# Reworked tail of the trunk (final expert sum, last normalisation, gated residual and output stores split over vector, gpsimd, scalar and sync engines), and one shared semaphore for two early row loads

A Trainium2 kernel in raw Bass, reviewed for correctness before it was run.

## The reference

~~~python
import math
import jax, jax.numpy as jnp
from jax import lax
import numpy as np
D_MODEL = 1024
BATCH = 1
SEQ = 256
DEPTH = 2
N_MIXERS = 2
N_EVEN = (DEPTH + 1) // 2
N_ODD = DEPTH // 2
N_MOD = 6
POOL_WINDOWS = (2, 4, 8, 16)
N_POOL_GROUPS = len(POOL_WINDOWS)
POOL_GROUP_DIM = D_MODEL // N_POOL_GROUPS
N_HEADS = 8
HEAD_DIM = D_MODEL // (2 * N_HEADS)
V_HEAD_DIM = 2 * HEAD_DIM
LAMBDA_VEC_INIT_STD = 0.1
N_BUCKETS = 32
MAX_DISTANCE = 128
Q_BLOCK = 128
D_FF = ((8 * D_MODEL // 3 + 255) // 256) * 256
N_EXPERTS = 8
TOP_K = 2
D_FF_EXPERT = 7 * D_MODEL // 2
EPS = 1e-6
kernel_name = "hybrid_pool_diffattn_moe_trunk"
def rms_norm(x, g):
    xf = x.astype(jnp.float32)
    y = xf * lax.rsqrt(jnp.mean(xf * xf, axis=-1, keepdims=True) + EPS)
    return (y * g.astype(jnp.float32)).astype(x.dtype)
def pool_mixer(h, w_grp, scale):
    B, S, D = h.shape
    hf = h.reshape(B, S, N_POOL_GROUPS, POOL_GROUP_DIM).astype(jnp.float32)
    cs = jnp.cumsum(hf, axis=1)
    count = jnp.arange(1, S + 1, dtype=jnp.float32)
    outs = []
    for g, w in enumerate(POOL_WINDOWS):
        csg = cs[:, :, g]
        lag = jnp.pad(csg, ((0, 0), (w, 0), (0, 0)))[:, :S]
        mean = (csg - lag) / jnp.minimum(count, float(w))[None, :, None]
        outs.append(mean - hf[:, :, g])
    pooled = jnp.stack(outs, axis=2).astype(h.dtype)
    mixed = jnp.einsum('bsgc,gce->bsge', pooled, w_grp)
    return mixed.reshape(B, S, D) * scale
def rel_bucket(q_pos, k_pos):
    n = jnp.maximum(q_pos[:, None] - k_pos[None, :], 0)
    max_exact = N_BUCKETS // 2
    nf = jnp.maximum(n, 1).astype(jnp.float32)
    large = max_exact + (jnp.log(nf / max_exact) / math.log(MAX_DISTANCE / max_exact)
                         * (N_BUCKETS - max_exact)).astype(jnp.int32)
    large = jnp.minimum(large, N_BUCKETS - 1)
    return jnp.where(n < max_exact, n, large)
def diff_attention(h, w_qkv, w_o, subln_g, lam_vecs, rel_bias, lambda_init):
    B, S, D = h.shape
    q, k, v = jnp.split(h @ w_qkv, 3, axis=-1)
    q = q.reshape(B, S, N_HEADS, 2, HEAD_DIM) * (HEAD_DIM ** -0.5)
    k = k.reshape(B, S, N_HEADS, 2, HEAD_DIM)
    v = v.reshape(B, S, N_HEADS, V_HEAD_DIM)
    lv = lam_vecs.astype(jnp.float32)
    lam = jnp.exp(jnp.sum(lv[0] * lv[1])) - jnp.exp(jnp.sum(lv[2] * lv[3])) + lambda_init
    n_blk = S // Q_BLOCK
    q_blocks = q.reshape(B, n_blk, Q_BLOCK, N_HEADS, 2, HEAD_DIM).transpose(1, 0, 2, 3, 4, 5)
    k_pos = jnp.arange(S)
    def attend(args):
        q_blk, blk = args
        q_pos = blk * Q_BLOCK + jnp.arange(Q_BLOCK)
        bias = rel_bias[rel_bucket(q_pos, k_pos)].astype(jnp.float32).transpose(2, 0, 1)
        s = jnp.einsum('bqhcd,bkhcd->bhcqk', q_blk, k).astype(jnp.float32) + bias[None, :, None]
        s = jnp.where(k_pos[None, :] <= q_pos[:, None], s, -jnp.inf)
        p = jax.nn.softmax(s, axis=-1)
        a = p[:, :, 0] - lam * p[:, :, 1]
        return jnp.einsum('bhqk,bkhe->bqhe', a.astype(v.dtype), v)
    o = lax.map(attend, (q_blocks, jnp.arange(n_blk)))
    o = o.transpose(1, 0, 2, 3, 4).reshape(B, S, N_HEADS, V_HEAD_DIM)
    o = rms_norm(o, subln_g) * (1.0 - lambda_init)
    return o.reshape(B, S, D) @ w_o
def swiglu(t, w_gu, w_down):
    g, u = jnp.split(t @ w_gu, 2, axis=-1)
    return (jax.nn.silu(g) * u) @ w_down
def moe_swiglu(h, w_router, w_gu, w_down):
    B, S, D = h.shape
    t = h.reshape(-1, D)
    logits = (t @ w_router).astype(jnp.float32)
    top_val, top_idx = lax.top_k(logits, TOP_K)
    top_w = jax.nn.softmax(top_val, axis=-1)
    gates = jnp.sum(jax.nn.one_hot(top_idx, N_EXPERTS, dtype=jnp.float32) * top_w[..., None], axis=1)
    out = jnp.zeros_like(t)
    for e in range(N_EXPERTS):
        out = out + gates[:, e:e + 1].astype(t.dtype) * swiglu(t, w_gu[e], w_down[e])
    return out.reshape(B, S, D)
def setup_inputs(seed: int = 0) -> dict:
    key = jax.random.key(seed)
    ks = jax.random.split(key, 17)
    f32 = jnp.float32
    D = D_MODEL
    nrm = lambda k, shape, fan_in: jax.random.normal(k, shape, f32) * (fan_in ** -0.5)
    return {
        "x": jax.random.normal(ks[0], (BATCH, SEQ, D), f32),
        "c": jax.random.normal(ks[1], (BATCH, D), f32),
        "w_mod": nrm(ks[2], (DEPTH, D, N_MOD * D), D) * 0.5,
        "b_mod": 0.01 * jax.random.normal(ks[3], (DEPTH, N_MOD * D), f32),
        "norm_g": 1.0 + 0.05 * jax.random.normal(ks[4], (DEPTH, 4, D), f32),
        "pool_w": nrm(ks[5], (N_EVEN, N_POOL_GROUPS, POOL_GROUP_DIM, POOL_GROUP_DIM), POOL_GROUP_DIM),
        "pool_scale": 1.0 + 0.1 * jax.random.normal(ks[6], (N_EVEN, D), f32),
        "w_qkv": nrm(ks[7], (N_ODD, D, 3 * D), D),
        "w_o": nrm(ks[8], (N_ODD, D, D), D),
        "subln_g": 1.0 + 0.05 * jax.random.normal(ks[9], (N_ODD, V_HEAD_DIM), f32),
        "lambda_vecs": LAMBDA_VEC_INIT_STD * jax.random.normal(ks[10], (N_ODD, 4, HEAD_DIM), f32),
        "rel_bias": 0.5 * jax.random.normal(ks[11], (N_BUCKETS, N_HEADS), f32),
        "ffn_w_gu": nrm(ks[12], (N_EVEN, D, 2 * D_FF), D),
        "ffn_w_down": nrm(ks[13], (N_EVEN, D_FF, D), D_FF),
        "w_router": nrm(ks[14], (N_ODD, D, N_EXPERTS), D),
        "moe_w_gu": nrm(ks[15], (N_ODD, N_EXPERTS, D, 2 * D_FF_EXPERT), D),
        "moe_w_down": nrm(ks[16], (N_ODD, N_EXPERTS, D_FF_EXPERT, D), D_FF_EXPERT),
    }
def reference(x, c, w_mod, b_mod, norm_g, pool_w, pool_scale, w_qkv, w_o, subln_g,
              lambda_vecs, rel_bias, ffn_w_gu, ffn_w_down, w_router, moe_w_gu, moe_w_down):
    mod_all = jnp.einsum('bd,lde->lbe', jax.nn.silu(c), w_mod) + b_mod[:, None]
    for i in range(DEPTH):
        j = i // 2
        shift1, scale1, gate1, shift2, scale2, gate2 = jnp.split(mod_all[i], N_MOD, axis=-1)
        h = rms_norm(x, norm_g[i, 0]) * (1.0 + scale1[:, None]) + shift1[:, None]
        if i % N_MIXERS == 0:
            y = pool_mixer(h, pool_w[j], pool_scale[j])
        else:
            lambda_init = 0.8 - 0.6 * math.exp(-0.3 * i)
            y = diff_attention(h, w_qkv[j], w_o[j], subln_g[j], lambda_vecs[j], rel_bias, lambda_init)
        x = x + gate1[:, None] * rms_norm(y, norm_g[i, 1])
        h = rms_norm(x, norm_g[i, 2]) * (1.0 + scale2[:, None]) + shift2[:, None]
        if i % 2 == 0:
            y = swiglu(h, ffn_w_gu[j], ffn_w_down[j])
        else:
            y = moe_swiglu(h, w_router[j], moe_w_gu[j], moe_w_down[j])
        x = x + gate2[:, None] * rms_norm(y, norm_g[i, 3])
    return x
_drawn_inputs = setup_inputs
def setup_inputs(seed=0):
    import zlib
    import numpy as np
    out = dict(_drawn_inputs(seed))
    spreads = {}
    factors = {}
    for name, (base, spread) in spreads.items():
        noise = np.random.default_rng([zlib.crc32(name.encode()), seed]).standard_normal(out[name].shape)
        drawn = base * np.exp(spread * noise) if base else spread * noise
        out[name] = __import__('jax').numpy.asarray(drawn.astype(out[name].dtype))
    for name, factor in factors.items():
        out[name] = (out[name] * factor).astype(out[name].dtype)
    return out
~~~

## The kernel before

This version passed the check below.

Parts that the change does not touch are left out, as marked.

~~~python
import math
from contextlib import ExitStack
import numpy as np
import concourse.bass as bass
from concourse import mybir
from concourse.alu_op_type import AluOpType as ALU
ACT = mybir.ActivationFunctionType
AX_X = mybir.AxisListType.X
F32 = mybir.dt.float32
F32R = mybir.dt.float32r
BF16 = mybir.dt.bfloat16
I32 = mybir.dt.int32
U32 = mybir.dt.uint32
P = 128
D = 1024
S = 256
T = S // P
KC = D // P
EPS = 1e-6
N_MOD = 6
WINDOWS = (2, 4, 8, 16)
NH = 8
HD = 64
N_BUCKETS = 32
MAX_DISTANCE = 128
FF = 2816
NE = 8
FE = 3584
LAMBDA_INIT = 0.8 - 0.6 * math.exp(-0.3 * 1)
NEG = -3.0e38
RAW = 6
SPL = 3
UNIT = 2048
FC = 256
NCF = FF // FC
FCE = 1792
NCE = FE // FCE
UNIT_E = FCE
RING = 16
HEAD_ORDER = (1, 0, 4, 3)
HEAD = [(1, 0), (1, 1), (1, 2), (1, 3), (0, 0), (0, 1), (2, 0), (0, 2), (2, 1), (0, 3), (2, 2), (2, 3),
        (4, 0), (4, 1), (4, 2), (4, 3), (3, 0), (3, 1), (3, 2), (3, 3)]
HEAD_BANK = {1: 7, 0: 0, 4: 2, 3: 3}
WIDE = 6
def summed(r):
    return sum(g != 2 for g, _ in HEAD[:r + 1])
FFN_MODS = [[], [(1, 0, 0), (1, 0, 1)], [(1, 0, 2), (1, 0, 3)], [(1, 1, 0), (1, 1, 1)], [(1, 1, 2), (1, 1, 3)],
            [(0, 5, 0), (0, 5, 1)], [(0, 5, 2), (0, 5, 3)], [(1, 2, 0), (1, 2, 1)], [(1, 2, 2), (1, 2, 3), (1, 3, 0)],
            [(1, 3, 1), (1, 3, 2), (1, 3, 3)]]
QKV_MODS = [[], [(1, 4, 0), (1, 4, 1)], [(1, 4, 2), (1, 4, 3)], [(1, 5, 0), (1, 5, 1)], [(1, 5, 2), (1, 5, 3)], []]
QKV_ORDER = (4, 0, 1, 2, 3, 5)
R_FFN, Q_FFN = len(HEAD), 0
# ... lines 53 to 56 left out
HT_PARTS = KC
EDGE = max(WINDOWS)
MIX_ORDER = (1, 0)
BAND = P + EDGE
# ... lines 61 to 66 left out
FFN_STEPS, R_LAST_DOWN, Q_LAST_DOWN, N_QKV_MODS = ffn_steps()
R_QKV, Q_QKV = R_LAST_DOWN + 1, Q_LAST_DOWN + 1
R_GROUP = [R_QKV + 2 * g + sum(len(m) for m in QKV_MODS[:g]) for g in range(6)]
R_WO, Q_WO = R_GROUP[5] + 2, Q_QKV + 12
R_MOE, Q_MOE = R_WO + 4, Q_WO + 4
PRE = 16
STEP = 24
EXPERT_UNITS = STEP * NCE
CAP = 96
ROUNDS = 3
GROUPS = CAP // 32
BLOCKS = FCE // P
PIECES = UNIT_E // 256
QUARTER = FCE // 4
assert EXPERT_UNITS % RING == 0 and CAP % 32 == 0
ROW = [[0, 1, 2, 3, 4, 5], [6, 0, 1, 2, 3, 4]]
ROW_ORDER = [[2, 5], [3, 2, 4, 5]]
ROW_BANK = [[None, None, 0, None, None, 2], [None, None, 0, 2, 6, 6]]
ROW_GAIN = {2: 1, 4: 2, 5: 3}
# ... lines 86 to 88 left out
IN_HALVES = [6, 7, 8, 12, 13, 14, 15]
Y2, X3 = (10, 12), (11, 13)
SCATTER_BANK = ((2, 3, 4, 5), (0, 1, 6, 7))
# ... lines 92 to 127 left out
def build_trunk(nc, x, c, w_mod, b_mod, norm_g, pool_w, pool_scale, w_qkv, w_o, subln_g, lambda_vecs,
                rel_bias, ffn_w_gu, ffn_w_down, w_router, moe_w_gu, moe_w_down,
                consts_in, pool_in, onehot_in, out):
    bias_dram = nc.dram_tensor("bias_by_distance", (NH, S + P), F32, kind="Internal").ap()
    bias_rows = nc.dram_tensor("bias_by_query", (P, NH, S + P), F32, kind="Internal").ap()
    h_dram = nc.dram_tensor("expert_input", (S, D), F32, kind="Internal").ap()
    choice_dram = [nc.dram_tensor(f"choice{i}", (P, 2 * T), F32, kind="Internal").ap() for i in range(ROUNDS)]
    acc_dram = [nc.dram_tensor(f"expert_sum{i}", (S + P, D), F32, kind="Internal").ap() for i in range(ROUNDS)]
    with ExitStack() as ctx:
        def sb(name, shape, dt=F32):
            return ctx.enter_context(nc.sbuf_tensor(name, shape, dt))
        def sem(name):
            return ctx.enter_context(nc.semaphore(name))
        def early(name, shape, dt=F32):
            return before_experts.enter_context(nc.sbuf_tensor(name, shape, dt))
        sb("pad0", [P, 32])
        raw = sb("raw", [P, RAW, UNIT])
        with ExitStack() as at_first:
            ring_w = at_first.enter_context(nc.sbuf_tensor("ring_w", [P, 2 * SPL, UNIT], F32))
# ... lines 147 to 150 left out
        with ExitStack() as at_first:
            turned_in = at_first.enter_context(nc.sbuf_tensor("turned_in", [P, D], F32))
            turned_act = at_first.enter_context(nc.sbuf_tensor("turned_act", [P, 2, GROUPS * QUARTER], F32))
        thi = sb("thi", [P, UNIT], F32R)
        tlo = sb("tlo", [P, UNIT], F32R)
        with ExitStack() as at_first:
            act_in = at_first.enter_context(nc.sbuf_tensor("act_in", [P, GROUPS * QUARTER], F32))
# ... lines 158 to 261 left out
        ps = ctx.enter_context(nc.psum_tensor("ps", [P, 8, 512], F32))
        def bank(b, n=512):
            return ps[:, b, 0:n]
        VALUE_BANK = (5, 5, 5, 5, 5, 6, 7, 5)
# ... lines 266 to 275 left out
        def tile_out(j, b, c0, n):
            return ps[32 * j:32 * j + 32, b, c0:c0 + n]
        def scattered_ps(t, half):
            b0, b1 = SCATTER_BANK[t][2 * half:2 * half + 2]
            return ps[:, b0:b1 + 1, 0:256]
        def by_quarter(x):
            return x.rearrange("p (q d) -> p q d", q=2)
        def gate_up_ps(up):
# ... lines 284 to 296 left out
        unit_done = sem("unit_done")
        unit_used = sem("unit_used")
        x_loaded = sem("x_loaded")
        c_loaded = sem("c_loaded")
        consts_loaded = sem("consts_loaded")
        more_consts_loaded = sem("more_consts_loaded")
        pool_loaded = [sem(f"pool_loaded{i}") for i in range(2)]
        small_loaded = sem("small_loaded")
        lam_loaded = sem("lam_loaded")
        pool_placed = sem("pool_placed")
        subln_loaded = sem("subln_loaded")
        wr_loaded = sem("wr_loaded")
        scale_loaded = sem("scale_loaded")
        gain_loaded = [sem(f"gain_loaded{i}") for i in range(2)]
        bmod_loaded = [sem(f"bmod_loaded{i}") for i in range(4)]
        first_gain_loaded = sem("first_gain_loaded")
        wide_ps = sem("wide_ps")
        wide_ready = sem("wide_ready")
        head_copied = sem("head_copied")
        first_hi = sem("first_hi")
        first_lo = sem("first_lo")
        mcol_loaded = sem("mcol_loaded")
        cols_ps = sem("cols_ps")
        cols_ready = sem("cols_ready")
        col_ps = sem("col_ps")
        col_step = sem("col_step")
        col_ready = sem("col_ready")
        m1_ps = sem("m1_ps")
# ... lines 325 to 409 left out
        y_two = sem("y_two")
        g_ps = sem("g_ps")
        g_hi = sem("g_hi")
        g_lo = sem("g_lo")
        g_turned = sem("g_turned")
        e_sg = sem("e_sg")
        e_act = sem("e_act")
        e_turned = sem("e_turned")
        y_ps = sem("y_ps")
        y_left = sem("y_left")
        y_right = sem("y_right")
        out_ready = sem("out_ready")
        stored_half = sem("stored_half")
        scat_ps = sem("scat_ps")
        scat_done = sem("scat_done")
        sum_done = sem("sum_done")
        stored = sem("stored")
        ring_loaded = [raw_loaded[(R_MOE + i) % RAW] for i in range(RAW)] + slot_loaded
        def loads_at(m):
            i = m % RING
            return 16 * (m // RING + 1) + (raw_loads(R_MOE + i) - 32 if i < RAW else 32 * (i < RAW + WIDE))
        block = ctx.enter_context(nc.Block())
        @block.sync
        def _(sp):
            def load(r, rounds, halves):
                if 3 <= r < RAW + WIDE:
                    _, landed, n = head_slot(r - 3)
                    sp.wait_ge(landed, n)
                if RAW + WIDE <= r < R_FFN + RAW:
                    u = r - RAW - WIDE if r < 2 * RAW + WIDE else r - RAW
                    if HEAD[u][0] == 2:
                        sp.wait_ge(gate_done, u + 1 - summed(u))
                    else:
                        sp.wait_ge(head_done, summed(u))
                if r >= R_FFN + RAW:
                    sp.wait_ge(unit_done, finished(r - RAW))
                dst, landed, _ = head_slot(r)
                for view, src in halves(dst):
                    sp.dma_start(view, src).then_inc(landed, 16)
            def mod_unit(l, g, pair):
                def halves(dst):
                    for kk in range(2):
                        yield (dst[:, kk * D:(kk + 1) * D],
                               w_mod[l].rearrange("(p k) f -> p k f", k=KC)[:, pair * 2 + kk, g * D:(g + 1) * D])
                return halves
            def gu_unit(w, width, chunk, kh):
                def halves(dst):
                    v = dst.rearrange("p (k g j) -> p k g j", k=4, g=2)
                    src = w.rearrange("(k p) f -> p k f", p=P)
# ... lines 459 to 461 left out
            def down_unit(w, chunk):
                def halves(dst):
                    for j in range(2):
                        yield dst[:, j * D:(j + 1) * D], w[bass.ds((chunk * 2 + j) * P, P), :]
                return halves
            def col_unit(w, col, kh):
                def halves(dst):
                    v = dst.rearrange("p (k j) -> p k j", k=4)
                    src = w.rearrange("(k p) f -> p k f", p=P)
                    for i in range(2):
                        yield v[:, 2 * i:2 * i + 2, :], src[:, kh * 4 + 2 * i:kh * 4 + 2 * i + 2, col:col + 512]
                return halves
            sp.dma_start(silu_c[:, :], c.rearrange("a (p k) -> (a p) k", k=KC)).then_inc(c_loaded, 16)
            for r, (g, pair) in enumerate(HEAD):
                load(r, 0, mod_unit(0, g, pair))
                if r == 1:
                    sp.dma_start(pool_band, pool_in.rearrange("p (g s) -> p g s", g=4)).then_inc(pool_loaded[0], 16)
                    sp.dma_start(xs[:, :, :], x[0].rearrange("(t p) d -> p t d", p=P)).then_inc(x_loaded, 16)
                if r == 3:
                    sp.dma_start(poolw, pool_w[0].rearrange("g (c p) e -> p g c e", p=P)).then_inc(pool_loaded[1], 16)
            w_gu, w_dn = ffn_w_gu[0], ffn_w_down[0]
            load(R_FFN, 0, gu_unit(w_gu, FF, 0, 0))
# ... lines 484 to 498 left out
            def experts(ps_no):
                u0 = ps_no * NE * EXPERT_UNITS
                def unit(m, e, later, last, src):
                    i = m % RING
                    if ps_no == 0 and m < RING and not last:
                        if i < RAW:
                            sp.wait_ge(unit_done, finished(R_MOE + i - RAW))
                        elif i == RAW:
                            sp.wait_ge(unit_used, Q_WO + 1)
                        elif i < RAW + 1 + 2 * SPL:
                            sp.wait_ge(unit_used, Q_WO + 2 + (i - RAW - 1) // 2)
                        elif i == RAW + 1 + 2 * SPL:
                            sp.wait_ge(gated, 2 * T + 2)
                        elif i == RAW + 2 + 2 * SPL:
                            sp.wait_ge(h_ready, 4 * T)
                        else:
                            sp.wait_ge(lg_ps, 2)
                    if ps_no or m >= RING or later:
                        sp.wait_ge(unit_used, Q_MOE + u0 + m - RING + 1 + EXPERT_UNITS * e)
                    sp.dma_start(ring[i], src).then_inc(ring_loaded[i], 16)
                def gate_up(e, c, m, at, later, last):
                    if ps_no == 0 and isinstance(e, int) and e == 0:
# ... lines 521 to 546 left out
                        expert(e, False)
                over = None
                if ps_no == 0:
                    sp.wait_ge(route_ready, 1)
                    over = sp.value_load(flag[0:1, 0:1], min_val=0, max_val=1)
                expert(NE - 1, True)
                return over
            over = experts(0)
            with sp.If(over > 0):
                for ps_no in range(1, ROUNDS):
                    experts(ps_no)
            rows_out = out[0].rearrange("(t p) d -> p t d", p=P)
            sp.wait_ge(out_ready, 2)
            sp.dma_start(rows_out[:, 0, :], xs[:, 0, :]).then_inc(stored, 16)
            sp.wait_ge(out_ready, 3)
            sp.dma_start(rows_out[:, 1, 0:512], xs[:, 1, 0:512]).then_inc(stored, 16)
            sp.wait_ge(stored, 16 * 2)
            sp.wait_ge(stored_half, 16)
        @block.gpsimd
        def _(pool):
            pool.dma_start(mcol[0:6 * KC, :], b_mod[0, :].rearrange("(r j) -> r j", j=P)).then_inc(mcol_loaded, 16)
            for i in range(3):
                pool.dma_start(mcol[(6 + i) * KC:(7 + i) * KC, :],
                               norm_g[i // 2, 2 * (i % 2), :].rearrange("(r j) -> r j", j=P)).then_inc(mcol_loaded, 16)
            pool.dma_start(consts[:, 0:2, :], consts_in[:, 0:2 * P].rearrange("p (i s) -> p i s", i=2)).then_inc(consts_loaded, 16)
            pool.dma_start(relb, rel_bias).then_inc(small_loaded, 16)
            pool.dma_start(onehot, onehot_in).then_inc(small_loaded, 16)
            pool.dma_start(wide_src[:, 0:D], pool_scale[0:1, :]).then_inc(scale_loaded, 16)
            pool.dma_start(wide_src[:, D:2 * D], norm_g[0, 1:2, :]).then_inc(first_gain_loaded, 16)
            pool.memset(rows[:, 2, :], 0.0).then_inc(rows_zeroed, 1)
            pool.wait_ge(rows_zeroed, 1)
            pool.dma_start(rows[0:1, 2, :], b_mod[0:1, 2 * D:3 * D]).then_inc(bmod_loaded[0], 16)
            pool.memset(bias_row[:, S:S + P], NEG).then_inc(dist_ready, 1)
            pool.memset(minus_half[:, :], -0.5).then_inc(half_ready, 1)
            pool.memset(rows[:, 5, :], 0.0).then_inc(rows_zeroed, 1)
            pool.memset(zeros[:, :], 0.0).then_inc(zeros_ready, 1)
            pool.wait_ge(rows_zeroed, 2)
            pool.dma_start(rows[0:1, 5, :], b_mod[0:1, 5 * D:6 * D]).then_inc(bmod_loaded[1], 16)
            def next_gain(i, before):
                pool.wait_ge(row_done, done_rank(*before))
                pool.dma_start(gain[:, i % 2, :], norm_g[i // 4, i % 4, :].partition_broadcast(P)).then_inc(gain_loaded[i % 2], 16)
            def inverse_roots(i, col):
                for t in range(T):
                    cc = 4 * i + col + t
                    pool.wait_ge(ss_ready, cc + 1)
                    if cc in IN_HALVES:
                        pool.tensor_scalar(ss[:, cc:cc + 1], ss[:, cc:cc + 1], ss_half[:, cc - Y1[0]:cc - Y1[0] + 1], EPS,
# ... lines 594 to 641 left out
            pool.wait_ge(o_ps, NH)
            pool.dma_start(gain[:, 0, :], norm_g[1, 2, :].partition_broadcast(P)).then_inc(gain_loaded[0], 16)
            next_gain(7, (1, 2))
            pool.wait_ge(unit_done, finished(R_WO + 3))
# ... lines 646 to 648 left out
            pool.tensor_copy(wr_wide[:, :, 0:NE], wr[:, :, :]).then_inc(moe_cleared, 1)
            pool.memset(moe_out, 0.0).then_inc(moe_cleared, 1)
            pool.wait_ge(moe_cleared, 3)
            for acc in acc_dram:
                pool.dma_start(acc[0:S, :].rearrange("(t p) d -> p t d", p=P), moe_out).then_inc(acc_cleared, 16)
                pool.dma_start(acc[S:S + P, :], moe_out[:, 0, :]).then_inc(acc_cleared, 16)
            inverse_roots(2, 2)
            inverse_roots(3, 0)
            pool.wait_ge(h_ready, 4 * T)
            pool.dma_start(h_dram.rearrange("(t p) d -> p t d", p=P), hs[:, :, :]).then_inc(h_stored, 16)
            pool.wait_ge(h_stored, 16)
            pool.wait_ge(acc_cleared, 32 * ROUNDS)
            def experts(ps_no):
# ... lines 662 to 701 left out
                scatter(NE - 2)
                pool.wait_ge(scattered, 16 * GROUPS * (b0 + NE - 1))
                dst = moe_out
                if ps_no:
                    pool.wait_ge(g_turned, j0 + NE - 1)
                    dst = hs[:, :, :]
                pool.dma_start(dst, acc_dram[ps_no][0:S, :].rearrange("(t p) d -> p t d", p=P)).then_inc(acc_loaded, 16)
                return over
            over = experts(0)
            with pool.If(over > 0):
                for ps_no in range(1, ROUNDS):
                    experts(ps_no)
            inverse_roots(3, 2)
        @block.scalar
        def _(act):
            def high(r, q, rounds=0, qo=0):
                act.wait_ge(raw_loaded[r % RAW], raw_loads(r) + 32 * rounds)
                if q >= SPL - 1:
                    act.wait_ge(unit_used, max(q - SPL + 1, 1) + qo)
                act.activation(whi[:, q % SPL, :], raw[:, r % RAW, :], ACT.Copy).then_inc(hi_ready, 1)
            def square_x(i, t):
                if i == 0:
                    act.wait_ge(x_loaded, 16)
                else:
                    act.wait_ge(x_done, T * (i - 1) + t + 1)
                act.activation(ysb[:, t, :], xs[:, t, :], ACT.Square, scale=D ** -0.5,
                               accum_out=ss[:, 4 * i + t:4 * i + t + 1]).then_inc(ss_ready, 1)
            def normalize_tile(i, t):
                act.wait_ge(rstd_ready, 4 * i + t + 1)
                act.activation(hs[:, t, :], xs[:, t, :], ACT.Copy, scale=rstd[:, 4 * i + t:4 * i + t + 1]).then_inc(h_ready, 1)
            def square_mixed(t):
                i = MIX_ORDER.index(t)
                act.wait_ge(mix_ps, i + 1)
                act.activation(hs[:, t, :].rearrange("p (h d) -> p h d", h=2), ps[:, 4 + 2 * t:6 + 2 * t, :],
                               ACT.Square, scale=D ** -0.5, accum_out=ss[:, 2 + i:3 + i]).then_inc(ss_ready, 1)
            def head_sum(g):
                act.wait_ge(head_done, 4 * HEAD_ORDER.index(g) + 4)
# ... lines 739 to 747 left out
            act.wait_ge(dist_ps, 1)
            act.activation(bias_row[:, 0:S], ps[0:NH, 5, 0:S], ACT.Copy, scale=HD ** 0.5).then_inc(dist_ready, 1)
            def copy_wide(i, b, dst):
                act.wait_ge(wide_ps, i + 1)
                act.copy(dst.rearrange("p (h d) -> p h d", h=2), ps[:, b:b + 2, :]).then_inc(wide_ready, 1)
            for t in range(T):
                square_x(0, t)
# ... lines 755 to 759 left out
            for b in range(4):
                act.wait_ge(pooled_ps, b + 1)
                for k in (2 * b, 2 * b + 1):
                    act.activation(pooled_t[:, k, :], ps[:, 4 + b, (k % 2) * S:(k % 2) * S + S], ACT.Copy,
                                   scale=modc[:, 0, k:k + 1]).then_inc(pooled_ready, 1)
            copy_wide(1, 1, gain[:, 1, :])
            square_mixed(1)
# ... lines 767 to 776 left out
            def first_high(k):
                u, kk = divmod(k, 4)
                act.wait_ge(raw_loaded[(R_FFN + u) % RAW], raw_loads(R_FFN + u))
                part = slice(512 * kk, 512 * kk + 512)
                act.activation(whi[:, u, part], raw[:, (R_FFN + u) % RAW, part], ACT.Copy).then_inc(hi_ready if kk == 3 else first_hi, 1)
            def high_shifted(k):
                act.wait_ge(ht_v, k + 1)
# ... lines 784 to 806 left out
            def modulate_tile(t, b):
                act.wait_ge(ht_ps, 4 + 2 * t + b + 1)
                for k0 in (4 * b, 4 * b + 2):
                    for k in (k0, k0 + 1):
                        act.activation(hv3[:, k, t * P:t * P + P], ps[:, 4 + 2 * t + b, (k % 4) * P:(k % 4) * P + P], ACT.Identity,
                                       scale=modc[:, 0, k:k + 1], bias=modc[:, 1, k:k + 1]).then_inc(ht_v, 1)
                    act.wait_ge(ht_v, KC + 8 * t + k0 + 2)
                    act.activation(thi3[:, k0:k0 + 2, t * P:t * P + P], hv3[:, k0:k0 + 2, t * P:t * P + P],
                                   ACT.Copy).then_inc(ht_hi, 1)
            def square_down_half(t):
                act.wait_ge(half_ps, t + 1)
                act.activation(hs[:, t, 0:512], ps[:, 4 + 2 * t, :], ACT.Square, scale=D ** -0.5,
                               accum_out=ss_half[:, Y1[t] - Y1[0]:Y1[t] - Y1[0] + 1]).then_inc(y_half, 1)
            def square_down(t):
                if t == 0:
# ... lines 822 to 922 left out
            def square_projected():
                act.wait_ge(wo_ps, 1)
                act.activation(hs[:, 0, :].rearrange("p (h d) -> p h d", h=2), ps[:, 4:6, :],
                               ACT.Square, scale=D ** -0.5, accum_out=ss[:, Y2[0]:Y2[0] + 1]).then_inc(ss_ready, 1)
            def square_sum():
                act.wait_ge(x_done, T * 2 + 1)
                act.activation(ysb[:, 0, :], xs[:, 0, :], ACT.Square, scale=D ** -0.5,
                               accum_out=ss[:, X3[0]:X3[0] + 1]).then_inc(ss_ready, 1)
            def square_projected_halves():
                act.wait_ge(unit_used, Q_MOE - 1)
                act.activation(hs[:, 1, 0:512], ps[:, 6, :], ACT.Square, scale=D ** -0.5,
                               accum_out=ss_half[:, Y2[1] - Y1[0]:Y2[1] - Y1[0] + 1]).then_inc(y_half, 1)
                act.wait_ge(unit_used, Q_MOE)
                act.activation(hs[:, 1, 512:D], ps[:, 7, :], ACT.Square, scale=D ** -0.5,
                               accum_out=ss[:, Y2[1]:Y2[1] + 1]).then_inc(ss_ready, 1)
            def square_sum_halves():
                act.wait_ge(tile_half, 3 * T + 2)
# ... lines 940 to 942 left out
                act.activation(ysb[:, 1, 512:D], xs[:, 1, 512:D], ACT.Square, scale=D ** -0.5,
                               accum_out=ss[:, X3[1]:X3[1] + 1]).then_inc(ss_ready, 1)
            def turned_shift():
                act.wait_ge(shift_turned_ps, 1)
                act.copy(shift_c, ps[:, 2, 0:256:32]).then_inc(shift_turned, 1)
            def parts_copied(i, src):
                act.wait_ge(shift_turned_ps, i + 2)
                act.copy((parts[0], parts[2], parts[1])[i], src).then_inc(shift_turned, 1)
            def turned(t, b):
                act.wait_ge(ht_ps, 4 * 2 + 2 * t + b + 1)
# ... lines 953 to 1011 left out
                over = None
                if ps_no == 0:
                    act.wait_ge(route_ready, 1)
                    over = act.value_load(flag[0:1, 0:1], min_val=0, max_val=1)
                expert(NE - 1, False, True)
                return over
            over = experts(0)
            with act.If(over > 0):
                for ps_no in range(1, ROUNDS):
                    experts(ps_no)
            for t in range(T):
                act.wait_ge(sum_done, 2 * t + 1)
                act.activation(by_quarter(hs[:, t, 0:512]), scattered_ps(t, 0), ACT.Square, scale=D ** -0.5,
                               accum_out=ss_half[:, 14 + t - Y1[0]:15 + t - Y1[0]]).then_inc(y_half, 1)
                act.wait_ge(sum_done, 2 * t + 2)
                act.activation(by_quarter(hs[:, t, 512:D]), scattered_ps(t, 1), ACT.Square, scale=D ** -0.5,
                               accum_out=ss[:, 14 + t:15 + t]).then_inc(ss_ready, 1)
            act.wait_ge(out_ready, 4)
            act.dma_start(out[0, P:S, 512:D], xs[:, 1, 512:D]).then_inc(stored_half, 16)
        @block.vector
        def _(dve):
            links = [0]
            def link(ins):
                links[0] += 1
                ins.then_inc(link_s, 1)
                dve.wait_ge(link_s, links[0])
            def low(r, q, rounds=0, qo=0):
                dve.wait_ge(hi_ready, q + 1 + qo)
                dve.tensor_tensor(wlo[:, q % SPL, :], raw[:, r % RAW, :], whi[:, q % SPL, :].bitcast(F32),
                                  ALU.subtract).then_inc(unit_done, 1)
            def low_from(dst, src, hi_part, sem_out):
                dve.tensor_tensor(dst, src, hi_part.bitcast(F32), ALU.subtract).then_inc(sem_out, 1)
            def gemv_unit(r, l, g, cols, n, rounds=0, ro=0, no=0):
                dve.wait_ge(raw_loaded[r % RAW], raw_loads(r) + 32 * rounds)
                row = rows[:, ROW[l][g], :]
                if n > 0:
                    dve.wait_ge(unit_done, finished(r - 1) + ro)
                dve.scalar_tensor_tensor(row, raw[:, r % RAW, 0:D], cols(0), row, ALU.mult, ALU.add).then_inc(gemv, 1)
                dve.wait_ge(gemv, n + 1 + no)
                dve.scalar_tensor_tensor(row, raw[:, r % RAW, D:2 * D], cols(1), row, ALU.mult, ALU.add).then_inc(unit_done, 1)
            def gemv_units(r, mods, n):
                for i, (l, g, pair) in enumerate(mods):
# ... lines 1054 to 1065 left out
            def finish_rows(l, groups):
                for g in groups:
# ... lines 1068 to 1077 left out
                    if g % 3 == 1:
                        dve.scalar_tensor_tensor(row, src, 1.0, gv, ALU.add, ALU.mult).then_inc(row_done, 1)
                    else:
                        dve.tensor_tensor(row, src, gv, ALU.mult).then_inc(row_done, 1)
            def inverse_root(i, col):
                cc = 4 * i + col
                dve.wait_ge(rstd_ready, cc + 1)
                return rstd[:, cc:cc + 1]
            def residual_mixer():
                gv = rows[:, ROW[0][2], :].rearrange("p (h d) -> p h d", h=2)
                dve.wait_ge(row_done, done_rank(0, 2))
                for t in range(T):
                    dve.wait_ge(ss_ready, 3 + MIX_ORDER.index(t))
                    dve.tensor_tensor(rows[:, t, :].rearrange("p (h d) -> p h d", h=2), ps[:, 4 + 2 * t:6 + 2 * t, :], gv,
                                      ALU.mult).then_inc(gated, 1)
                    rs = inverse_root(0, 2 + MIX_ORDER.index(t))
                    dve.wait_ge(gated, t + 1)
                    dve.scalar_tensor_tensor(xs[:, t, :], rows[:, t, :], rs, xs[:, t, :], ALU.mult, ALU.add).then_inc(x_done, 1)
            def gated_tile(l, g, t, y_col):
                gv = rows[:, ROW[l][g], :].rearrange("p (h d) -> p h d", h=2)
                dve.wait_ge(ss_ready, y_col + 1)
                dve.tensor_tensor(ysb[:, t, :].rearrange("p (h d) -> p h d", h=2), ps[:, 4 + 2 * t:6 + 2 * t, :], gv,
                                  ALU.mult).then_inc(gated, 1)
            def residual_tile(t, base, y_col):
                dve.wait_ge(rstd_ready, y_col + 1)
                dve.wait_ge(gated, base + t + 1)
                dve.scalar_tensor_tensor(xs[:, t, :], ysb[:, t, :], rstd[:, y_col:y_col + 1], xs[:, t, :],
                                         ALU.mult, ALU.add).then_inc(x_done, 1)
            def scale_columns(i, n, src):
                dve.wait_ge(col_ps, n)
                dve.scalar_tensor_tensor(modc[:, 4, :], src, 1.0, cols[:, 3 * i + 1, :], ALU.add, ALU.add).then_inc(col_step, 1)
                dve.wait_ge(col_step, i + 1)
                return dve.tensor_tensor(modc[:, 2 * i, :], modc[:, 4, :], cols[:, 6 + i, :], ALU.mult)
# ... lines 1111 to 1508 left out
                if ps_no == 0:
                    for e in range(1, NE - 1):
                        expert(e, False, False)
                else:
                    with dve.Fori(1, NE - 1) as e:
                        expert(e, False, False)
                over = None
                if ps_no == 0:
                    dve.wait_ge(route_ready, 1)
                    over = dve.value_load(flag[0:1, 0:1], min_val=0, max_val=1)
                expert(NE - 1, False, True)
                return over
            def add_scattered(ps_no, done, stay=False):
                for t in range(T):
                    for half in range(2):
                        dve.wait_ge(scat_ps, 4 * ps_no + 2 * t + half + 1)
                        src = scattered_ps(t, half)
                        dst = by_quarter(moe_out[:, t, half * 512:half * 512 + 512])
                        dve.tensor_tensor(src if stay else dst, dst, src, ALU.add).then_inc(done, 1)
            over = experts(0)
            with dve.If(over > 0):
                dve.wait_ge(acc_loaded, 16)
                for ps_no in range(1, ROUNDS):
                    add_scattered(ps_no - 1, scat_done)
                    link_less = dve.tensor_scalar(posm[:, :, :], posm[:, :, :], float(-CAP), None, ALU.add)
                    link_less.then_inc(over_ready, 1)
                    dve.wait_ge(over_ready, ps_no)
                    experts(ps_no)
                    dve.wait_ge(acc_loaded, 16 * (ps_no + 1))
                    dve.wait_ge(scat_done, 4 * ps_no)
                    dve.tensor_tensor(moe_out, moe_out, hs[:, :, :], ALU.add).then_inc(acc_added, 1)
                    dve.wait_ge(acc_added, ps_no)
                dve.wait_ge(scat_ps, 4 * ROUNDS)
            dve.wait_ge(acc_loaded, 16)
            add_scattered(0, sum_done, stay=True)
            gv = rows[:, ROW[1][5], :]
            dve.wait_ge(row_done, done_rank(1, 5))
            for t in range(T):
                for half in range(2):
                    y = scattered_ps(t, half)
                    dve.wait_ge((y_half, ss_ready)[half], (T + 2, 15)[half] + t)
                    dve.tensor_tensor(y, y, by_quarter(gv[:, half * 512:half * 512 + 512]), ALU.mult).then_inc(gated, 1)
                rs = inverse_root(3, 2 + t)
                for half in range(2):
                    dve.wait_ge(gated, T * 3 + 2 * t + half + 1)
                    x = by_quarter(xs[:, t, half * 512:half * 512 + 512])
                    dve.scalar_tensor_tensor(x, scattered_ps(t, half), rs, x, ALU.mult, ALU.add).then_inc(out_ready, 1)
        @block.tensor
        def _(pe):
            def row_sum(l, g):
                for h in range(2):
                    mm = pe.matmul(bank(ROW_BANK[l][g] + h), ones, rows[:, ROW[l][g], h * 512:h * 512 + 512], start=True, stop=True)
                mm.then_inc(row_ps, 1)
            def turn_heads(b):
                pe.wait_ge(on_ready, 2 * b + 2)
                if b > 1:
                    pe.wait_ge(ot_lo, b - 1)
                for k in (2 * b, 2 * b + 1):
                    for t in range(T):
# ... lines 1568 to 1598 left out
                mm.then_inc(col_ps, 1)
            pe.wait_ge(silu_ready, 1)
            head_units(range(0, 2))
            pe.wait_ge(consts_loaded, 16)
            pe.wait_ge(mcol_loaded, 64)
            pe.transpose(ps[:, 6, 0:9 * KC], mcol, ident[0:9 * KC, 0:9 * KC]).then_inc(cols_ps, 1)
            pe.wait_ge(small_loaded, 32)
            pe.matmul(ps[0:NH, 5, 0:S], relb, onehot, start=True, stop=True).then_inc(dist_ps, 1)
            def spread(i, b):
                for h in range(2):
                    mm = pe.matmul(bank(b + h), ones[0:1, :], wide_src[:, i * D + h * 512:i * D + h * 512 + 512], start=True, stop=True)
                mm.then_inc(wide_ps, 1)
            pe.wait_ge(scale_loaded, 16)
            spread(0, 2)
            head_units(range(2, 4))
            turn_columns(1)
            pe.wait_ge(wide_ready, 1)
            pe.wait_ge(pool_placed, 2)
            for g in range(4):
                mm = pe.matmul(ps[:, 3, g * EDGE:g * EDGE + EDGE], ones, pool_band[:, g, 0:EDGE], start=(g == 0), stop=True,
                               skip_group_check=True)
            mm.then_inc(m1_ps, 1)
            pe.wait_ge(dist_ready, 2)
            pe.wait_ge(col_ready, 1)
            pe.wait_ge(h_ready, T)
            for b in range(4):
                for t in range(T):
                    for k in (2 * b, 2 * b + 1):
                        c0 = (k % 2) * S
                        g = k // 2
                        if t == 0:
                            mm = pe.matmul(ps[:, 4 + b, c0:c0 + BAND], hs[:, 0, k * P:k * P + P], pool_band[:, g, 0:BAND],
                                           start=(k % 2 == 0), stop=False, skip_group_check=True)
                        else:
                            mm = pe.matmul(ps[:, 4 + b, c0 + P:c0 + S], hs[:, 1, k * P:k * P + P], pool_m[:, g, :],
                                           start=False, stop=True, skip_group_check=True)
                mm.then_inc(pooled_ps, 1)
            pe.wait_ge(first_gain_loaded, 16)
            spread(1, 1)
            head_units((4, 5))
            def mix(t):
                for g in range(4):
                    for k in range(2):
                        mm = pe.matmul(ps[:, 4 + 2 * t + g // 2, (g % 2) * FC:(g % 2) * FC + FC],
                                       pooled_t[:, 2 * g + k, t * P:t * P + P], poolw[:, g, k, :],
                                       start=(g % 2 == 0 and k == 0), stop=(k == 1), skip_group_check=True)
                mm.then_inc(mix_ps, 1)
            pe.wait_ge(scale_folded, 2)
            pe.wait_ge(pooled_ready, KC)
            mix(MIX_ORDER[0])
# ... lines 1649 to 1664 left out
            pe.wait_ge(zeros_ready, 1)
            pe.wait_ge(gated, 1)
            keep_clock(3, 16)
            turn_columns(4)
            pe.wait_ge(gated, T)
            keep_clock(3, 8)
            head_units((16,))
# ... lines 1672 to 2071 left out
def kernel(x, c, w_mod, b_mod, norm_g, pool_w, pool_scale, w_qkv, w_o, subln_g, lambda_vecs, rel_bias,
# ... lines 2073 to 2083 left out
    aps = {name: nc.dram_tensor(name, a.shape, F32, kind="ExternalInput").ap() for name, a in arrays.items()}
    out = nc.dram_tensor("out", (1, S, D), F32, kind="ExternalOutput").ap()
# ... lines 2086 to 2089 left out
~~~

## The change

The tail now adds the last expert's scattered PSUM result into `moe_out` in SBUF, so the scalar engine squares SBUF data and the vector engine can multiply tile 1 by its gain before the squares are finished. Tile 0 takes a fused scale-and-gain into a spent weight slot, `raw[:, 0, 0:D]`, and gpsimd adds that to `xs` while the vector engine finishes tile 1. Stores follow two counters: `first_out_ready` for tile 0 and `out_ready` for tile 1. The loads of `pool_scale` and the first gain row now share `wide_loaded`, with one wait for both.

~~~diff
--- before.py
+++ after.py
@@ -305,12 +305,11 @@
         lam_loaded = sem("lam_loaded")
         pool_placed = sem("pool_placed")
         subln_loaded = sem("subln_loaded")
         wr_loaded = sem("wr_loaded")
-        scale_loaded = sem("scale_loaded")
+        wide_loaded = sem("wide_loaded")
         gain_loaded = [sem(f"gain_loaded{i}") for i in range(2)]
         bmod_loaded = [sem(f"bmod_loaded{i}") for i in range(4)]
-        first_gain_loaded = sem("first_gain_loaded")
         wide_ps = sem("wide_ps")
         wide_ready = sem("wide_ready")
         head_copied = sem("head_copied")
         first_hi = sem("first_hi")
@@ -418,8 +417,9 @@
         y_ps = sem("y_ps")
         y_left = sem("y_left")
         y_right = sem("y_right")
         out_ready = sem("out_ready")
+        first_out_ready = sem("first_out_ready")
         stored_half = sem("stored_half")
         scat_ps = sem("scat_ps")
         scat_done = sem("scat_done")
         sum_done = sem("sum_done")
@@ -555,11 +555,11 @@
             with sp.If(over > 0):
                 for ps_no in range(1, ROUNDS):
                     experts(ps_no)
             rows_out = out[0].rearrange("(t p) d -> p t d", p=P)
-            sp.wait_ge(out_ready, 2)
+            sp.wait_ge(first_out_ready, 2)
             sp.dma_start(rows_out[:, 0, :], xs[:, 0, :]).then_inc(stored, 16)
-            sp.wait_ge(out_ready, 3)
+            sp.wait_ge(out_ready, 1)
             sp.dma_start(rows_out[:, 1, 0:512], xs[:, 1, 0:512]).then_inc(stored, 16)
             sp.wait_ge(stored, 16 * 2)
             sp.wait_ge(stored_half, 16)
         @block.gpsimd
@@ -570,10 +570,10 @@
                                norm_g[i // 2, 2 * (i % 2), :].rearrange("(r j) -> r j", j=P)).then_inc(mcol_loaded, 16)
             pool.dma_start(consts[:, 0:2, :], consts_in[:, 0:2 * P].rearrange("p (i s) -> p i s", i=2)).then_inc(consts_loaded, 16)
             pool.dma_start(relb, rel_bias).then_inc(small_loaded, 16)
             pool.dma_start(onehot, onehot_in).then_inc(small_loaded, 16)
-            pool.dma_start(wide_src[:, 0:D], pool_scale[0:1, :]).then_inc(scale_loaded, 16)
-            pool.dma_start(wide_src[:, D:2 * D], norm_g[0, 1:2, :]).then_inc(first_gain_loaded, 16)
+            pool.dma_start(wide_src[:, 0:D], pool_scale[0:1, :]).then_inc(wide_loaded, 16)
+            pool.dma_start(wide_src[:, D:2 * D], norm_g[0, 1:2, :]).then_inc(wide_loaded, 16)
             pool.memset(rows[:, 2, :], 0.0).then_inc(rows_zeroed, 1)
             pool.wait_ge(rows_zeroed, 1)
             pool.dma_start(rows[0:1, 2, :], b_mod[0:1, 2 * D:3 * D]).then_inc(bmod_loaded[0], 16)
             pool.memset(bias_row[:, S:S + P], NEG).then_inc(dist_ready, 1)
@@ -710,9 +710,15 @@
             over = experts(0)
             with pool.If(over > 0):
                 for ps_no in range(1, ROUNDS):
                     experts(ps_no)
+            def first_tile():
+                for half in range(2):
+                    part = slice(half * 512, half * 512 + 512)
+                    pool.wait_ge(gated, T * 3 + 2 + half + 1)
+                    pool.tensor_tensor(xs[:, 0, part], xs[:, 0, part], raw[:, 0, part], ALU.add).then_inc(first_out_ready, 1)
             inverse_roots(3, 2)
+            first_tile()
         @block.scalar
         def _(act):
             def high(r, q, rounds=0, qo=0):
                 act.wait_ge(raw_loaded[r % RAW], raw_loads(r) + 32 * rounds)
@@ -1020,14 +1026,14 @@
                 for ps_no in range(1, ROUNDS):
                     experts(ps_no)
             for t in range(T):
                 act.wait_ge(sum_done, 2 * t + 1)
-                act.activation(by_quarter(hs[:, t, 0:512]), scattered_ps(t, 0), ACT.Square, scale=D ** -0.5,
+                act.activation(hs[:, t, 0:512], moe_out[:, t, 0:512], ACT.Square, scale=D ** -0.5,
                                accum_out=ss_half[:, 14 + t - Y1[0]:15 + t - Y1[0]]).then_inc(y_half, 1)
                 act.wait_ge(sum_done, 2 * t + 2)
-                act.activation(by_quarter(hs[:, t, 512:D]), scattered_ps(t, 1), ACT.Square, scale=D ** -0.5,
+                act.activation(hs[:, t, 512:D], moe_out[:, t, 512:D], ACT.Square, scale=D ** -0.5,
                                accum_out=ss[:, 14 + t:15 + t]).then_inc(ss_ready, 1)
-            act.wait_ge(out_ready, 4)
+            act.wait_ge(out_ready, 2)
             act.dma_start(out[0, P:S, 512:D], xs[:, 1, 512:D]).then_inc(stored_half, 16)
         @block.vector
         def _(dve):
             links = [0]
@@ -1517,15 +1523,15 @@
                     dve.wait_ge(route_ready, 1)
                     over = dve.value_load(flag[0:1, 0:1], min_val=0, max_val=1)
                 expert(NE - 1, False, True)
                 return over
-            def add_scattered(ps_no, done, stay=False):
+            def add_scattered(ps_no, done):
                 for t in range(T):
                     for half in range(2):
                         dve.wait_ge(scat_ps, 4 * ps_no + 2 * t + half + 1)
                         src = scattered_ps(t, half)
                         dst = by_quarter(moe_out[:, t, half * 512:half * 512 + 512])
-                        dve.tensor_tensor(src if stay else dst, dst, src, ALU.add).then_inc(done, 1)
+                        dve.tensor_tensor(dst, dst, src, ALU.add).then_inc(done, 1)
             over = experts(0)
             with dve.If(over > 0):
                 dve.wait_ge(acc_loaded, 16)
                 for ps_no in range(1, ROUNDS):
@@ -1539,21 +1545,26 @@
                     dve.tensor_tensor(moe_out, moe_out, hs[:, :, :], ALU.add).then_inc(acc_added, 1)
                     dve.wait_ge(acc_added, ps_no)
                 dve.wait_ge(scat_ps, 4 * ROUNDS)
             dve.wait_ge(acc_loaded, 16)
-            add_scattered(0, sum_done, stay=True)
+            add_scattered(0, sum_done)
             gv = rows[:, ROW[1][5], :]
             dve.wait_ge(row_done, done_rank(1, 5))
-            for t in range(T):
-                for half in range(2):
-                    y = scattered_ps(t, half)
-                    dve.wait_ge((y_half, ss_ready)[half], (T + 2, 15)[half] + t)
-                    dve.tensor_tensor(y, y, by_quarter(gv[:, half * 512:half * 512 + 512]), ALU.mult).then_inc(gated, 1)
-                rs = inverse_root(3, 2 + t)
-                for half in range(2):
-                    dve.wait_ge(gated, T * 3 + 2 * t + half + 1)
-                    x = by_quarter(xs[:, t, half * 512:half * 512 + 512])
-                    dve.scalar_tensor_tensor(x, scattered_ps(t, half), rs, x, ALU.mult, ALU.add).then_inc(out_ready, 1)
+            def halves(x, half):
+                return by_quarter(x[:, half * 512:half * 512 + 512])
+            for half in range(2):
+                dve.wait_ge(sum_done, 2 + half + 1)
+                dve.tensor_tensor(scattered_ps(1, half), halves(moe_out[:, 1, :], half), halves(gv, half), ALU.mult).then_inc(gated, 1)
+            rs = inverse_root(3, 2)
+            for half in range(2):
+                dve.wait_ge(sum_done, half + 1)
+                dve.scalar_tensor_tensor(halves(raw[:, 0, 0:D], half), halves(moe_out[:, 0, :], half), rs, halves(gv, half),
+                                         ALU.mult, ALU.mult).then_inc(gated, 1)
+            rs = inverse_root(3, 3)
+            for half in range(2):
+                dve.wait_ge(gated, T * 3 + half + 1)
+                x = halves(xs[:, 1, :], half)
+                dve.scalar_tensor_tensor(x, scattered_ps(1, half), rs, x, ALU.mult, ALU.add).then_inc(out_ready, 1)
         @block.tensor
         def _(pe):
             def row_sum(l, g):
                 for h in range(2):
@@ -1607,9 +1618,9 @@
             def spread(i, b):
                 for h in range(2):
                     mm = pe.matmul(bank(b + h), ones[0:1, :], wide_src[:, i * D + h * 512:i * D + h * 512 + 512], start=True, stop=True)
                 mm.then_inc(wide_ps, 1)
-            pe.wait_ge(scale_loaded, 16)
+            pe.wait_ge(wide_loaded, 32)
             spread(0, 2)
             head_units(range(2, 4))
             turn_columns(1)
             pe.wait_ge(wide_ready, 1)
@@ -1632,9 +1643,8 @@
                         else:
                             mm = pe.matmul(ps[:, 4 + b, c0 + P:c0 + S], hs[:, 1, k * P:k * P + P], pool_m[:, g, :],
                                            start=False, stop=True, skip_group_check=True)
                 mm.then_inc(pooled_ps, 1)
-            pe.wait_ge(first_gain_loaded, 16)
             spread(1, 1)
             head_units((4, 5))
             def mix(t):
                 for g in range(4):
~~~

## The check

The check is the build for the chip, then a run in the instruction-level simulator with its race detector on. The run must end, and the outputs must be finite and agree with the reference within bounds. The ways it can end:

A. it passes
B. a data race: two accesses to the same memory (SBUF, PSUM or DRAM) that nothing orders, a PSUM bank conflict among them
C. a semaphore race: a wait that different increments can meet, or an increment or clear that is not ordered with a wait and can change what the wait sees
D. deadlock or hang: instructions wait on each other for ever, whether the build finds the cycle, the simulator stops, or the run times out
E. NaN or inf turns up in an output or on the way
F. wrong values: finite, but they differ from the reference by more than the check allows
G. a read of memory that was never written or still holds another tile's data, or an access out of bounds
H. the build refuses the kernel: no space, an operand or instruction that the hardware rules do not allow, or a check of the builder such as low-precision accumulation
I. the chip stops the program with an error

## The review, before the run

**Scratch in `raw[:, 0, 0:D]` (least trusted).**
- This slot belongs to the expert weight ring, so its last load and last matmul read must precede the vector write.
- Each ring unit is loaded by DMA and consumed by a matmul. The scatter matmuls that raise `scat_ps` come after the last expert's products on the same in-order engine.
- `add_scattered(0, sum_done)` waits `scat_ps` up to 4 before the vector engine reaches the scratch write. No load is outstanding, because every loaded unit has been used.
- In the overflow branch, `dve.wait_ge(scat_ps, 4 * ROUNDS)` gives the same order.
- The two halves write disjoint columns 0:512 and 512:1024.

**`gated` counts.**
- The old tail waited from `T * 3 + 1`, so the base is 6.
- The new order is tile 1 halves at 7 and 8, then scratch halves at 9 and 10.
- Gpsimd waits `T * 3 + 2 + half + 1`, which is 9 and 10. The vector engine waits 7 and 8 before reading `scattered_ps(1, half)`.
- Only the vector engine increments this semaphore in the tail, in order.

**`moe_out` in place.**
- The gpsimd load is covered by `dve.wait_ge(acc_loaded, 16)`.
- Scalar reads wait `sum_done` at `2 * t + 1` and `2 * t + 2`.
- Vector re-reads wait `sum_done` 3 and 4 for tile 1, then 1 and 2 for tile 0. Nothing writes `moe_out` afterwards.
- The accumulator load already lands while the last expert runs, so that region is not in use by expert work.

**PSUM.**
- The scalar engine no longer reads the scatter banks, so dropping the vector waits on `y_half` and `ss_ready` removes no needed protection.
- Tile 1 products go to banks 0, 1 and 6, 7. The matmuls there are finished and the vector engine's own reads are covered by `sum_done`.
- Each instruction has at most one PSUM input.

**`xs`.**
- Tile 0 is now written by gpsimd. Earlier scalar reads are closed by gpsimd's `h_ready, 4 * T` wait and its `ss_ready` waits. The vector write is behind `x_done`, which the scalar engine waited on, and is also behind `gated`.
- The vector engine no longer touches tile 0 of `xs`. Tile 1 stays with the vector engine.

**Stores.**
- `first_out_ready` reaches 2 after both gpsimd halves, and tile 0 is stored after that.
- `out_ready` now has two increments. SP waits 1 for columns 0:512 and the scalar queue waits 2 for 512:1024.
- `stored` totals 32 and `stored_half` totals 16, matching the final waits.

**Cycle check.**
- Gpsimd finishes both columns of `inverse_roots(3, 2)` before `first_tile()`. Those need only `ss_ready` 15 and 16, which depend on `sum_done`.
- The vector engine then gets `rstd_ready` 15, raises `gated` 9 and 10, and gets `rstd_ready` 16. No loop exists.

**Roots and numerics.**
- `inverse_root(3, 2)` reads column 14 for tile 0 and `inverse_root(3, 3)` reads column 15 for tile 1.
- `(moe * rs) * gain + x` differs from the old order only in fp32 rounding.

**Early loads.**
- Two DMAs of 16 each on `wide_loaded` and a single wait for 32 leave no ambiguous partial count. Neither DMA depends on the tensor engine.
- `spread(1, 1)` comes later on the same engine, so it is covered.
- Two semaphores are removed and two added.

**Shapes and build.**
- `halves` yields `[P, 2, 256]` views that match `scattered_ps`.
- The scalar squares use matching `[P, 512]` views.
- The gpsimd add uses SBUF fp32 operands only.
- A remaining risk is a name in the omitted lines, such as another use of a removed semaphore or of an outer `halves`. Nothing shown has one.

Chances: A 90%, B 4%, C 1%, D 1%, E 0.5%, F 1%, G 1%, H 1%, I 0.5%.

Forecast: A

## The result

The version passed the check.

## An earlier try

An earlier version of this change failed with a data race:

~~~text
PsumBankConflict: PSUM bank conflict (core 0): Activation READ(ps) and the earlier DVE READ(ps) both use PSUM bank 0, partitions 0-31, and nothing orders them: the earlier instruction is DVE instruction #582 and engine Activation is only synchronized with DVE instructions through #580. Two engines may not access one 2048-byte PSUM bank within the same 32-partition quadrant at the same time, reads included and whether or not their bytes overlap (here partitions 0-127 on DVE and 0-127 on Activation): the bank is one single-ported RAM per partition and the hardware does not arbitrate. On trn2 the NEFF runs to completion and NRT reports TRAINIUM_NC_ERROR_TYPE_PSUM_COLLISION (NRT_EXEC_COMPLETED_WITH_ERR, code 1004), a colliding read can return corrupted data and a colliding Activation or DVE write is mostly dropped; measured for every pairing of a PE write, an Activation read or write and a DVE read or write in one block, clean across quadrants and across banks. Order the two with a semaphore wait, or put them on different banks. (neuron-cc's scheduler fences such pairs, in a pass concourse does not run; Tile serializes the accesses to each PSUM bank.)
[cut]
~~~

From that version to this one:

~~~diff
--- before.py
+++ after.py
@@ -709,19 +709,19 @@
                 return over
             over = experts(0)
             with pool.If(over > 0):
                 for ps_no in range(1, ROUNDS):
                     experts(ps_no)
             def first_tile():
                 for half in range(2):
                     part = slice(half * 512, half * 512 + 512)
                     pool.wait_ge(gated, T * 3 + 2 + half + 1)
-                    pool.tensor_tensor(xs[:, 0, part], xs[:, 0, part], moe_out[:, 0, part], ALU.add).then_inc(first_out_ready, 1)
+                    pool.tensor_tensor(xs[:, 0, part], xs[:, 0, part], raw[:, 0, part], ALU.add).then_inc(first_out_ready, 1)
             inverse_roots(3, 2)
             first_tile()
         @block.scalar
         def _(act):
             def high(r, q, rounds=0, qo=0):
                 act.wait_ge(raw_loaded[r % RAW], raw_loads(r) + 32 * rounds)
                 if q >= SPL - 1:
                     act.wait_ge(unit_used, max(q - SPL + 1, 1) + qo)
                 act.activation(whi[:, q % SPL, :], raw[:, r % RAW, :], ACT.Copy).then_inc(hi_ready, 1)
@@ -1021,22 +1021,22 @@
                     over = act.value_load(flag[0:1, 0:1], min_val=0, max_val=1)
                 expert(NE - 1, False, True)
                 return over
             over = experts(0)
             with act.If(over > 0):
                 for ps_no in range(1, ROUNDS):
                     experts(ps_no)
             for t in range(T):
                 act.wait_ge(sum_done, 2 * t + 1)
-                act.activation(by_quarter(hs[:, t, 0:512]), scattered_ps(t, 0), ACT.Square, scale=D ** -0.5,
+                act.activation(hs[:, t, 0:512], moe_out[:, t, 0:512], ACT.Square, scale=D ** -0.5,
                                accum_out=ss_half[:, 14 + t - Y1[0]:15 + t - Y1[0]]).then_inc(y_half, 1)
                 act.wait_ge(sum_done, 2 * t + 2)
-                act.activation(by_quarter(hs[:, t, 512:D]), scattered_ps(t, 1), ACT.Square, scale=D ** -0.5,
+                act.activation(hs[:, t, 512:D], moe_out[:, t, 512:D], ACT.Square, scale=D ** -0.5,
                                accum_out=ss[:, 14 + t:15 + t]).then_inc(ss_ready, 1)
             act.wait_ge(out_ready, 2)
             act.dma_start(out[0, P:S, 512:D], xs[:, 1, 512:D]).then_inc(stored_half, 16)
         @block.vector
         def _(dve):
             links = [0]
             def link(ins):
                 links[0] += 1
                 ins.then_inc(link_s, 1)
@@ -1518,58 +1518,58 @@
                 else:
                     with dve.Fori(1, NE - 1) as e:
                         expert(e, False, False)
                 over = None
                 if ps_no == 0:
                     dve.wait_ge(route_ready, 1)
                     over = dve.value_load(flag[0:1, 0:1], min_val=0, max_val=1)
                 expert(NE - 1, False, True)
                 return over
-            def add_scattered(ps_no, done, stay=False):
+            def add_scattered(ps_no, done):
                 for t in range(T):
                     for half in range(2):
                         dve.wait_ge(scat_ps, 4 * ps_no + 2 * t + half + 1)
                         src = scattered_ps(t, half)
                         dst = by_quarter(moe_out[:, t, half * 512:half * 512 + 512])
-                        dve.tensor_tensor(src if stay else dst, dst, src, ALU.add).then_inc(done, 1)
+                        dve.tensor_tensor(dst, dst, src, ALU.add).then_inc(done, 1)
             over = experts(0)
             with dve.If(over > 0):
                 dve.wait_ge(acc_loaded, 16)
                 for ps_no in range(1, ROUNDS):
                     add_scattered(ps_no - 1, scat_done)
                     link_less = dve.tensor_scalar(posm[:, :, :], posm[:, :, :], float(-CAP), None, ALU.add)
                     link_less.then_inc(over_ready, 1)
                     dve.wait_ge(over_ready, ps_no)
                     experts(ps_no)
                     dve.wait_ge(acc_loaded, 16 * (ps_no + 1))
                     dve.wait_ge(scat_done, 4 * ps_no)
                     dve.tensor_tensor(moe_out, moe_out, hs[:, :, :], ALU.add).then_inc(acc_added, 1)
                     dve.wait_ge(acc_added, ps_no)
                 dve.wait_ge(scat_ps, 4 * ROUNDS)
             dve.wait_ge(acc_loaded, 16)
-            add_scattered(0, sum_done, stay=True)
+            add_scattered(0, sum_done)
             gv = rows[:, ROW[1][5], :]
             dve.wait_ge(row_done, done_rank(1, 5))
             def halves(x, half):
                 return by_quarter(x[:, half * 512:half * 512 + 512])
             for half in range(2):
                 dve.wait_ge(sum_done, 2 + half + 1)
-                dve.tensor_tensor(halves(moe_out[:, 1, :], half), scattered_ps(1, half), halves(gv, half), ALU.mult).then_inc(gated, 1)
+                dve.tensor_tensor(scattered_ps(1, half), halves(moe_out[:, 1, :], half), halves(gv, half), ALU.mult).then_inc(gated, 1)
             rs = inverse_root(3, 2)
             for half in range(2):
                 dve.wait_ge(sum_done, half + 1)
-                dve.scalar_tensor_tensor(halves(moe_out[:, 0, :], half), scattered_ps(0, half), rs, halves(gv, half),
+                dve.scalar_tensor_tensor(halves(raw[:, 0, 0:D], half), halves(moe_out[:, 0, :], half), rs, halves(gv, half),
                                          ALU.mult, ALU.mult).then_inc(gated, 1)
             rs = inverse_root(3, 3)
             for half in range(2):
                 dve.wait_ge(gated, T * 3 + half + 1)
                 x = halves(xs[:, 1, :], half)
-                dve.scalar_tensor_tensor(x, halves(moe_out[:, 1, :], half), rs, x, ALU.mult, ALU.add).then_inc(out_ready, 1)
+                dve.scalar_tensor_tensor(x, scattered_ps(1, half), rs, x, ALU.mult, ALU.add).then_inc(out_ready, 1)
         @block.tensor
         def _(pe):
             def row_sum(l, g):
                 for h in range(2):
                     mm = pe.matmul(bank(ROW_BANK[l][g] + h), ones, rows[:, ROW[l][g], h * 512:h * 512 + 512], start=True, stop=True)
                 mm.then_inc(row_ps, 1)
             def turn_heads(b):
                 pe.wait_ge(on_ready, 2 * b + 2)
                 if b > 1:
~~~

## Why

It holds because no engine other than the vector engine touches the scatter banks in the tail as printed, and because every SBUF buffer shared there is either only read or is handed over by a count.

**The PSUM banks decide it.** The kernel before kept the sum in PSUM and let the scalar engine square it there. The vector multiplies then waited on `(y_half, ss_ready)[half]`. This version drops that wait, so the multiplies of tile 1 wait on `sum_done` but on no square, and may run while the scalar engine is squaring.

The earlier try shows what that costs if the squares stay in PSUM. `SCATTER_BANK[1]` is (0, 1, 6, 7), so tile 1's first half lies in banks 0 and 1. The scalar square of that half waits for `sum_done` 3, the add of the same half. On the vector engine the next read of bank 0 after that add is the multiply of the same half. The report says the scalar engine was synchronized only through #580 and the vector read was #582, both on bank 0. Both accesses are reads, and the report counts reads.

Here `add_scattered(0, sum_done)` puts the sum in `moe_out`, and the scalar engine squares `moe_out[:, t, 0:512]` and `moe_out[:, t, 512:D]` in SBUF. The scatter banks are then read by the adds, written by the tile 1 products and read by the last step, all on the vector engine. The products wait for `sum_done` 3 and 4, and the last step waits for `gated` 7 and 8.

**`moe_out` after its sums.** The squares and the multiplies both read it, and nothing writes it later. The earlier try stored the tile 1 product in `moe_out`, which was harmless to squares reading PSUM. Kept beside SBUF squares, that write would have nothing ordering it after the scalar read (not run). With the squares in SBUF the tile 1 product therefore goes elsewhere, into the scatter banks. The tile 0 product waits for the tile 0 root, which follows the tile 0 squares, so a write of it to `moe_out` would already have been ordered after them (not run); this version puts it into `raw[:, 0, 0:D]`. Gpsimd reads the tile 0 product, so that one has to be in SBUF.

**`raw[:, 0, 0:D]`.** This is a weight slot. An expert takes 24 × 2 = 48 units through a ring of 16, so each slot is loaded three times per expert. All four `scat_ps` waits, and the wait in `inverse_root(3, 2)`, come before the scratch write. The scattered result needs every weight of the last expert, so the last load and the last read of the slot are past. The tensor engine's own lines are left out, and the passing run stands in for them.

**The `gated` ranks.** The base is `T * 3` = 6. Tile 1 raises 7 and 8, the scratch halves raise 9 and 10. Gpsimd waits for 9 and 10 (`T * 3 + 2 + half + 1`). Leaving out the `+ 2` would release it on tile 1's products, with nothing to order its read after the scratch write (not run).

**No cycle.** All four sums precede the vector engine's first wait for a root. The scalar squares need only those sums, gpsimd's roots follow the squares, and `first_tile()` follows the roots.

**The shared load count.** `wide_loaded` gets 16 from each of two DMAs and is waited on once, at 32. A wait at 16 could be met by parts of both loads (not run).

The evidence does not say whether the checked run took the `over > 0` branch. The printed report of the earlier try shows one fault and is cut, so it does not test the other parts alone.

## On a chip

The pass says nothing about speed: by the Trainium skill's SBUF page, a vector instruction with two SBUF inputs contends with a gpsimd instruction that reads SBUF. The fused tile 0 product of the second half has `moe_out` and `gv` in SBUF and may meet gpsimd's add of the first half, so the gain from the split is open until it is measured. No chip run is shown.

## The review in hindsight

The forecast was right. The deciding step was "The scalar engine no longer reads the scatter banks, so dropping the vector waits on `y_half` and `ss_ready` removes no needed protection." The earlier try fails exactly where that sentence is untrue. "Nothing writes `moe_out` afterwards" closes the other half of the move, since the squares now read that buffer while the vector engine runs on. The ranks 7 to 10 on `gated` were counted correctly.

Two small flaws remain. "The scatter matmuls that raise `scat_ps` come after the last expert's products on the same in-order engine" is stated as read, though no printed line shows it; the need of the scattered result for every weight of the last expert would have carried the point. In the cycle check, "The vector engine then gets `rstd_ready` 15" reads as if both roots had to come first. The vector engine can take the tile 0 root while gpsimd is still on the tile 1 root.

## What to carry to other kernels

When a wait between two engines is removed, list every PSUM bank both still touch before the next shared semaphore, reads included: the earlier try failed on two reads of bank 0. Moving one reader to SBUF removes that conflict, but it makes the SBUF buffer shared, so check where the other engine now writes its results. When several products raise one semaphore in a new order, recount each wait against its rank.
